# A change to a kernel

A Trainium2 kernel in raw Bass. Each change is traced through the code before it is run; then its result is given, and at the end why.

## The inputs

From the reference program:

~~~python
D_MODEL = 2048
BATCH = 1
SEQ = 256
DEPTH = 1
D_MIX = D_MODEL
DA_WIDTH = D_MIX // 2
DA_HEADS = 8
DA_V_DIM = DA_WIDTH // DA_HEADS
DA_HEAD_DIM = DA_V_DIM // 2
HG_WIDTH = D_MIX - DA_WIDTH
HG_HEADS = 8
HG_V_DIM = HG_WIDTH // HG_HEADS
HG_K_DIM = 128
HG_KEY_WIDTH = HG_HEADS * HG_K_DIM
HG_CHUNK = 64
SPLIT_SIZES = (DA_WIDTH, DA_WIDTH, DA_WIDTH, HG_KEY_WIDTH, HG_KEY_WIDTH, HG_WIDTH, HG_WIDTH)
D_IN = sum(SPLIT_SIZES)
Q_BLOCK = 128
NUM_BUCKETS = 32
MAX_DISTANCE = 128
N_MEM = 256
MEM_HEADS = 4
MEM_HEAD_DIM = D_MODEL // MEM_HEADS
D_FF = 5632
CONV_WIDTH = 3
EPS = 1e-6
CHUNK = 64
HEAD_DIM = 128
D_MIX_2 = D_MODEL
W_A = 6 * HEAD_DIM
W_B = 6 * HEAD_DIM
N_POOL_GROUPS = 4
POOL_WINDOWS = (2, 4, 8, 16)
G_C = HEAD_DIM
W_C = N_POOL_GROUPS * G_C
D_IN_TOT = 3 * W_A + 2 * W_B + W_C
K_SHORT = 3
K_CONFORMER = 31
K_FFN = 3
RMS_EPS = 1e-6
LN_EPS = 1e-5
_drawn_inputs = setup_inputs
def setup_inputs(seed=0):
    out = dict(first_inputs(seed))
    for name, value in second_inputs(seed + 1).items():
        if name != "x":
            out[name + "_2"] = value
    return out
def setup_inputs(seed=0):
    import zlib
    import numpy as np
    out = dict(_drawn_inputs(seed))
    spreads = {}
    factors = {'lam_q1': 8.0,
     'norm_mem_w': 4.077,
     'mem_kv_norm_w': 2.868,
     'conv_b': 3.121,
     'conv_b_bias_2': 6.047,
     'ln_b_bias_2': 8.0,
     'conv_ffn_bias_2': 7.009}
    for name, (base, spread) in spreads.items():
        noise = np.random.default_rng([zlib.crc32(name.encode()), seed]).standard_normal(out[name].shape)
        drawn = base * np.exp(spread * noise) if base else spread * noise
        out[name] = __import__('jax').numpy.asarray(drawn.astype(out[name].dtype))
    for name, factor in factors.items():
        out[name] = (out[name] * factor).astype(out[name].dtype)
    return out
~~~

## The kernel

This version passes the check below. Parts that the changes do not touch are left out, as marked.

~~~python
import concourse.bass as bass
from concourse import mybir
from contextlib import ExitStack, contextmanager
F32 = mybir.dt.float32
F32R = mybir.dt.float32r
U32 = mybir.dt.uint32
ALU = mybir.AluOpType
ACT = mybir.ActivationFunctionType
AX = mybir.AxisListType.X
P = 128
TOK = 256
DM = 2048
KT = DM // P
FF = 5632
FT = FF // P
HEADS = 8
CH = 64
NCHK = TOK // CH
MH = 4
MHT = KT // MH
CONF_TAPS = 31
WB = 768
SLOTS = 4
CW = 1024
BANK = 512
# ... lines 26 to 28 left out
BIAS_SCALE = 8.0
# ... lines 30 to 32 left out
UPAD = 2
PPAD = 16
GPAD = CONF_TAPS - 1
GEMMS = [
# ... lines 37 to 45 stand in the diff
def plan():
    found, chunk, block = {}, 0, 0
    evac = {"act": 0, "dve": 0, "x": 0}
    for name, tiles, blocks, kt, token_major, reader in GEMMS:
        g = Gemm()
        g.name, g.tiles, g.blocks, g.kt, g.token_major, g.reader = name, tiles, blocks, kt, token_major, reader
        g.chunks = kt * tiles // 8
        g.first_chunk = chunk
        g.first_block = block
        g.banks = tiles // 2
        g.first_evac = evac[reader]
        g.before = found[GEMMS[len(found) - 1][0]] if found else None
        chunk += g.chunks * blocks
        block += blocks
        evac[reader] += g.banks * blocks
        g.end_chunk = chunk
        g.end_evac = evac[reader]
        found[name] = g
    return found, chunk
# ... lines 65 to 71 stand in the diff
    ("pool", 2, False), ("gated", 1, True), ("conf", 3, False), ("gated_on", 2, True), ("up_2", 8, False), ("down_2", FT, True),
]
def group_plan():
    ready, src, r, s = {}, {}, 0, 0
    for name, n, by_dve in GROUPS:
        ready[name], src[name] = r, s
# ... lines 78 to 89 left out
PCOL = {}
NPAR = 0
for _name, _n in PARAMS:
    PCOL[_name] = NPAR
# ... lines 94 to 102 left out
def spread(ap, n):
    dims = [list(d) for d in ap.ap]
    return bass.AP(ap.tensor, ap.offset, [dims[0], [0, n]] + dims[1:])
# ... lines 106 to 108 left out
LEVELS, CARRY, NHG = 0, 7 * P, 7 * P + TOK
class Steps:
    def __init__(self, eng, sem, count=0):
        self.eng, self.sem, self.n, self.off = eng, sem, count, 0
    def inc(self, ins):
        ins.then_inc(self.sem, 1)
        self.n += 1
        return self.n + self.off
    def wait(self, value=None):
        self.eng.wait_ge(self.sem, self.n + self.off if value is None else value)
    @contextmanager
    def loop(self, reg, passes, per):
        start = self.n
        self.off = reg * per
        yield
        assert self.n - start == per, (self.n - start, per)
        self.off = 0
        self.n = start + passes * per
def build(nc, A):
    GM, NCHUNK = plan()
    READY, SRC = group_plan()
    SUM_BANK = sum_banks(GM)
    ctx = ExitStack()
    with ctx:
        at = [16512]
        def place(name, shape, dt=F32, offset=None):
            size = 4
            for d in shape[1:]:
                size *= d
            where = at[0] if offset is None else offset
            if offset is None:
                at[0] += (size + 31) // 32 * 32
            return nc.alloc_sbuf_tensor_at(name, shape, dt, offset=where)
        def sem(name):
            return ctx.enter_context(nc.semaphore(name))
        raw = place("raw", [P, SLOTS, CW])
        w_hi = place("w_hi", [P, SLOTS, CW], F32R)
        w_lo = place("w_lo", [P, SLOTS, CW], F32R)
# ... lines 147 to 154 stand in the diff
        relb = place("relb", [P, HEADS])
        decay = place("decay", [P, HEADS, NCHK])
        w_pair = place("w_pair", [P, 2, KT])
        rstd = place("rstd", [P, 2, TOK])
        arena = at[0]
        end = 229344
        room = end - arena
        KB = 1024
        def inside(name, shape, offset, dt=F32):
            size = 4
            for d in shape[1:]:
                size *= d
            assert offset + size <= room, (name, offset, size, room)
            return place(name, shape, dt, offset=arena + offset)
# ... lines 169 to 176 left out
        bias = inside("bias", [P, HEADS, TOK], 56 * KB)
# ... lines 178 to 193 left out
        r_b = place("r_b", [P, HEADS, TOK], offset=x_at + 8 * KB)
        state = inside("state", [P, 3, HEADS, P], 24 * KB)
        mem_x = inside("mem_x", [P, KT, TOK], 0)
        mq = inside("mq", [P, KT, TOK], 0)
        mk = inside("mk", [P, KT, TOK], 16 * KB)
# ... lines 199 to 209 stand in the diff
        acc = inside("acc", [P, 6, TOK], 39 * KB)
        ub = inside("ub", [P, 2, 2, TOK], 45 * KB)
        ua = inside("ua", [P, 3, 2, TOK], 49 * KB)
        cvp = inside("cvp", [P, 2, UPAD + TOK], 55 * KB)
        ya = inside("ya", [P, 2, TOK], 58 * KB)
        px = inside("px", [P, 4, PPAD + TOK], 60 * KB)
        pa = inside("pa", [P, 4, PPAD + TOK], 65 * KB)
        pb = inside("pb", [P, 4, PPAD + TOK], 70 * KB)
        pw = inside("pw", [P, 4, P], 75 * KB)
        lnz = inside("lnz", [P, 6, TOK], 77 * KB)
        yres = place("yres", [P, KT, TOK], F32, offset=op_at)
        ps = ctx.enter_context(nc.psum_tensor("ps", [P, 8, BANK], F32))
        rel_dram = nc.dram_tensor("rel_dram", [HEADS, NREL], F32, kind="Internal").ap()
        def pc(name, i=0, n=1):
            return par[:, PCOL[name] + i:PCOL[name] + i + n]
        def cc(name, i=0, n=P):
            return con[:, CCOL[name] + i:CCOL[name] + i + n]
        ident, ones = cc("ident"), cc("ones")
        raw_loaded = [sem(f"raw_loaded{i}") for i in range(SLOTS)]
        params_loaded, consts_loaded, x_loaded = sem("params_loaded"), sem("consts_loaded"), sem("x_loaded")
        mem_loaded, pool_w_loaded = sem("mem_loaded"), sem("pool_w_loaded")
        table_loaded, rel_stored, rel_loaded = sem("table_loaded"), sem("rel_stored"), sem("rel_loaded")
        hi_rounded, chunk_split, chunk_used = sem("hi_rounded"), sem("chunk_split"), sem("chunk_used")
        act_evac, dve_evac, x_updated = sem("act_evac"), sem("dve_evac"), sem("x_updated")
# ... lines 234 to 236 left out
        operand_src, operand_hi, operand_ready = sem("operand_src"), sem("operand_hi"), sem("operand_ready")
        std_ready = sem("std_ready")
        dve_steps, act_steps = sem("dve_steps"), sem("act_steps")
        rel_sum, rel_copied, bias_flipped, bias_made = (sem(n) for n in ("rel_sum", "rel_copied", "bias_flipped", "bias_made"))
        lam_summed, lam_exped, lb_shifted, lb_exped = (sem(n) for n in ("lam_summed", "lam_exped", "lb_shifted", "lb_exped"))
        logits_done, negmax_done, probs_done, attn_done = (sem(n) for n in ("logits_done", "negmax_done", "probs_done", "attn_done"))
        attn_turned, attn_t_done, av_done, da_copied = (sem(n) for n in ("attn_turned", "attn_t_done", "av_done", "da_copied"))
        head_sq, head_mean, head_rstd = sem("head_sq"), sem("head_mean"), sem("head_rstd")
        gate_act, forget_made, log_made, cum_made = (sem(n) for n in ("gate_act", "forget_made", "log_made", "cum_made"))
        cum_exp, kdec_exp, kdec_made = sem("cum_exp"), sem("kdec_exp"), sem("kdec_made")
        kdec_turned, kdec_t_done, diff_made, diff_exp = (sem(n) for n in ("kdec_turned", "kdec_t_done", "diff_made", "diff_exp"))
        level_in, level_mm, level_kept = sem("level_in"), sem("level_mm"), sem("level_kept")
# ... lines 249 to 255 stand in the diff
        shared_ready, stored = sem("shared_ready"), sem("stored")
        shared_added, kk_ready, x_reloaded = sem("shared_added"), sem("kk_ready"), sem("x_reloaded")
        block = ctx.enter_context(nc.Block())
        def attention_steps(slots):
            return {k: t for t, k in enumerate(slots)}
        HOSTS = ("hg_i", 0), ("hg_fm", 0), ("hg_fm", 1), ("hg_fm", 2)
        HOST_PE = [3, 5, 7, 9, 11, 13, 15]
        HOST_EW = [c + 2 for c in HOST_PE]
        def results(parity, i):
            return ps[:, 4 * parity + i].rearrange("p (a t) -> p a t", a=2)
        def run_product(eng, g, split, piece, first=None, extra=None, also=None, slots=None, loops=()):
# ... lines 267 to 284 left out
            last = g.blocks - 1 if extra or also else g.blocks
            pairs = (last - 1) // 2
            if pairs < 2 or also:
                pairs = 0
            if pairs:
                par0 = (g.first_block + 1) % 2
                with eng.Fori(0, pairs) as m:
                    with ExitStack() as inner:
                        for steps, count in loops:
                            inner.enter_context(steps.loop(m, pairs, 2 * count))
                        for d in range(2):
# ... lines 296 to 301 stand in the diff
                for i in ([k - SLOTS] if at is None else at.get(k, ())):
                    piece(last, i, parity)
            return go
        def by_slot(fn, k0, pairs):
            def go(k):
                if 0 <= k - k0 < len(pairs):
                    fn(pairs[k - k0])
            return go
        def both(*fns):
            def go(k):
                for fn in fns:
                    fn(k)
            return go
        def at_slot(slot, fn):
            def go(k):
                if k == slot:
                    fn()
            return go
# ... lines 320 to 328 left out
        LN_BANKS = (3, 7)
        @block.sync
        def _(sp):
# ... lines 332 to 341 stand in the diff
            pool.dma_start(con[:, :], A["consts"]).then_inc(consts_loaded, 16)
            pool.dma_start(lam_in[:, :, :], A["lam"].partition_broadcast(P)).then_inc(consts_loaded, 16)
            pool.dma_start(relb[0:33, :], A["rel_bias"]).then_inc(table_loaded, 16)
            pool.dma_start(onehot[:, :], A["onehot"]).then_inc(table_loaded, 16)
            pool.dma_start(flip[:, :], A["flip"]).then_inc(table_loaded, 16)
# ... lines 347 to 417 left out
        def _(act):
            steps = Steps(act, act_steps)
            def split(u, s):
                act.wait_ge(raw_loaded[s], 16 * u + 16)
                if not isinstance(u, int) or u > 0:
                    act.wait_ge(chunk_used, SLOTS * u + (s - SLOTS + 1))
                nc.scalar.activation(w_hi[:, s], raw[:, s], ACT.Copy).then_inc(hi_rounded, 1)
            def read_out(ins):
                ins.then_inc(act_evac, 1)
            def block_done(g, b):
                act.wait_ge(chunk_used, g.first_chunk + g.chunks * b + g.chunks)
# ... lines 429 to 431 left out
                def piece(b, i, parity):
                    if i == 0:
                        block_done(g, b)
                        act.wait_ge(root_ready, STD_END[slot])
                    read_out(nc.scalar.activation(dst(b, i), ps[:, 4 * parity + i], ACT.Copy,
                                                  scale=small[:, 56 + 2 * slot + i // 2:57 + 2 * slot + i // 2]))
                return piece
            def root(n, by_token=False):
                act.wait_ge(sum_done, n + 1)
                slot = STATS[n][1]
                nc.scalar.activation(rstd[:, slot], ps[:, SUM_BANK[n], 0:TOK], ACT.Sqrt, scale=1.0 / DM, bias=cc("eps", 0, 1)).then_inc(std_ready, 1)
                if by_token:
                    nc.scalar.activation(small[:, 56 + 2 * slot:58 + 2 * slot], ps[:, SUM_BANK[n], TOK:TOK + 2], ACT.Sqrt,
                                         scale=1.0 / DM, bias=cc("eps", 0, 1)).then_inc(std_ready, 1)
# ... lines 446 to 581 left out
            def memory_attention(turn, t):
# ... lines 583 to 589 left out
                if 2 <= t < 6:
# ... lines 591 to 595 left out
                    nc.scalar.activation(mp_t[:, h % 2, :, qb * P:(qb + 1) * P],
                                         ps[:, bank0 + 1, 0:TOK].rearrange("p (k t) -> p k t", k=2), ACT.Copy).then_inc(mp_t_done, 1)
                if t in (4, 6):
                    for j in range(2):
                        q = 2 * (2 * turn + (t - 4) // 2) + j
                        act.wait_ge(mpv_done, q + 1)
                        nc.scalar.activation(op_hi[:, 2 * q:2 * q + 2], ps[:, bank0 + 2 + j].rearrange("p (a t) -> p a t", a=2), ACT.Copy).then_inc(operand_hi, 1)
            run_product(act, GM["mem_q"], split, nothing,
                        both(tail(GM["mem_v"], mv_out, PAIRS_AT_ONCE), by_slot(mq_pair, SLOTS, range(4, 8)), at_slot(14, lambda: root(2))),
# ... lines 605 to 626 stand in the diff
                nc.scalar.activation(rstd[:, 1], rstd[:, 1], ACT.Sqrt, scale=1.0 / DM, bias=cc("eps", 0, 1)).then_inc(std_ready, 1)
            def conf_gate(b):
                act.wait_ge(dve_evac, GM["conf"].first_evac + 2 * b + 2)
                nc.scalar.activation(ub[:, 1], ub[:, 1], ACT.Sigmoid).then_inc(conf_gated, 1)
            def beside_conf(b, k):
                if (b, k) == (1, 6):
# ... lines 633 to 639 stand in the diff
                    if tap == 1:
                        act.wait_ge(conf_used, 3)
                    if tap > 4:
                        act.wait_ge(shared_added, tap - 4)
                    for e in range(2):
                        ins = nc.scalar.activation(hbuf[:, tap % 4, e], glu[:, 4 + e, tap:tap + TOK], ACT.Copy, scale=pc("conv_b_w_2", 6 * tap + 4 + e))
                    ins.then_inc(shared_ready, 1)
# ... lines 647 to 682 left out
            def take_y(g):
                def piece(b, i, parity):
                    if i == 0:
                        block_done(g, b)
                    read_out(nc.scalar.activation(yres[:, 8 * b + 2 * i:8 * b + 2 * i + 2], results(parity, i), ACT.Copy))
                return piece
            def last_y(g, turn):
                piece, parity = take_y(g), (g.first_block + 1) % 2
                block_done(g, 1)
                for i in range(4):
                    nc.scalar.activation(hbuf[:, i], results(parity, i), ACT.Square).then_inc(y_squared, 1)
                for i in range(4):
                    piece(1, i, parity)
                root(5 + 2 * turn)
            y_slots = {SLOTS + i: (i,) for i in range(4)}
            run_product(act, GM["out_2"], split, take_y(GM["out_2"]), at_slot(6, lambda: gated_hi(2)), slots=y_slots)
# ... lines 699 to 707 stand in the diff
            steps = Steps(dve, dve_steps)
            upd = Steps(dve, x_updated)
            STT = nc.vector.scalar_tensor_tensor
            TT = nc.vector.tensor_tensor
            TS = nc.vector.tensor_scalar
            def split(u, s):
                dve.wait_ge(hi_rounded, SLOTS * u + (s + 1))
                TT(w_lo[:, s], raw[:, s], w_hi[:, s].bitcast(F32), ALU.subtract).then_inc(chunk_split, 1)
            def nothing(b, i, parity):
                pass
            def block_done(g, b):
                dve.wait_ge(chunk_used, g.first_chunk + g.chunks * b + g.chunks)
            def add_to_x(g):
                def piece(b, i, parity):
                    if i == 0:
                        block_done(g, b)
                    t = x[:, 8 * b + 2 * i:8 * b + 2 * i + 2]
                    upd.inc(TT(t, results(parity, i), t, ALU.add))
                return piece
            def scale_out(dst, parity, i, slot):
                TT(dst, results(parity, i), spread(rstd[:, slot], 2), ALU.mult).then_inc(dve_evac, 1)
            def take(g, dst, slot):
                def piece(b, i, parity):
                    if i == 0:
                        block_done(g, b)
                    scale_out(dst(b, i), parity, i, slot)
                return piece
            def inverse_root(n, by_token=False):
                slot = STATS[n][1]
                dve.wait_ge(std_ready, STD_END[n] - (1 if n == 4 else 0))
                nc.vector.reciprocal(rstd[:, slot], rstd[:, slot]).then_inc(root_ready, 1)
                if by_token:
                    nc.vector.reciprocal(small[:, 56 + 2 * slot:58 + 2 * slot], small[:, 56 + 2 * slot:58 + 2 * slot]).then_inc(root_ready, 1)
                dve.wait_ge(root_ready, STD_END[n] - (1 if n == 4 else 0))
# ... lines 742 to 896 left out
            def keep(level):
                dve.wait_ge(level_mm, level + 1)
                if level:
                    dve.wait_ge(level_kept, level)
                else:
                    steps.wait(cleared)
                mask = hg_con[:, LEVELS + level * P:LEVELS + (level + 1) * P].bitcast(U32)
                (nc.vector.copy_predicated(r_h[:, :, :].rearrange("p h t -> p (h t)").rearrange("p (n t) -> p n t", t=P), spread(mask, 2 * HEADS),
                                                    ps[:, 4 * (level % 2):4 * (level % 2) + 4].rearrange("p b t -> p (b t)").rearrange("p (n t) -> p n t", t=P))).then_inc(level_kept, 1)
# ... lines 906 to 965 left out
            def memory_attention(turn, t):
# ... lines 967 to 981 left out
                if t in (4, 6):
                    for j in range(2):
                        q = 2 * (2 * turn + (t - 4) // 2) + j
                        rest_of(op_hi[:, 2 * q:2 * q + 2], op_lo[:, 2 * q:2 * q + 2], ps[:, bank0 + 2 + j].rearrange("p (a t) -> p a t", a=2), READY["mem_o"] + q)
            mq_out = take(GM["mem_q"], lambda b, i: mq[:, 8 * b + 2 * i:8 * b + 2 * i + 2], 0)
            run_product(dve, GM["mem_q"], split, mq_out, slots=PAIRS_AT_ONCE,
                        first=both(by_slot(mq_pair, SLOTS, range(4, 8)), at_slot(15, lambda: inverse_root(2))),
                        extra=lambda k: memory_attention(0, HOST_EW.index(k)) if k in HOST_EW else None)
# ... lines 990 to 1046 stand in the diff
                steps.wait()
                TT(rstd[:, 1], rstd[:, 1], ps[:, SUM_BANK[4], TOK:2 * TOK], ALU.mult).then_inc(second_square, 1)
                dve.wait_ge(std_ready, STD_END[4])
                nc.vector.reciprocal(rstd[:, 1], rstd[:, 1]).then_inc(root_ready, 1)
                dve.wait_ge(root_ready, STD_END[4])
                steps.inc(TT(rstd[:, 1], rstd[:, 1], rstd[:, 0], ALU.mult))
                steps.wait()
# ... lines 1054 to 1092 left out
            def beside_conf(b, k):
                if (b, k) == (1, 6):
                    two_roots()
                if (b, k) in CONF_AT:
                    conf_out(b - 1)
                if (b, k - 1) in CONF_AT:
                    conf_glu(b - 1)
# ... lines 1100 to 1106 stand in the diff
                             lambda k: some_taps(4) if k > 6 else None))
            pad = lambda buf, lo, back: buf[:, lo:4, PPAD - back:PPAD - back + TOK]
            def window_sums(n):
                src, dst = (px, pa, pb, pa)[n], (pa, pb, pa, pb)[n]
                steps.inc(TT(pad(dst, n, 0), pad(src, n, 0), pad(src, n, 1 << n), ALU.add))
                steps.wait()
# ... lines 1113 to 1215 left out
            add_norm = y_to_x("norm_mix_post_2")
            upd.wait()
            inverse_root(5)
            for j in range(5):
                if j < 4:
# ... lines 1221 to 1231 stand in the diff
                add_norm(j)
        @block.tensor
        def _(pe):
            def mm(out, lhsT, rhs, start, stop):
                return nc.tensor.matmul(out, lhsT, rhs, start=start, stop=stop, skip_group_check=True)
            evacs = {"act": act_evac, "dve": dve_evac, "x": x_updated}
            order = [(g, b) for g in GM.values() for b in range(g.blocks)]
            def product(g, hi, lo, ready, at=None):
                def one(b, parity):
# ... lines 1241 to 1246 left out
                    for c in range(g.chunks):
# ... lines 1248 to 1266 left out
                        else:
                            for j in range(8):
# ... lines 1269 to 1273 left out
                                last = mm(out, w_lo[:, s, cs], hi[:, k], False, k == g.kt - 1)
                        last.then_inc(chunk_used, 1)
                peeled = min(2, g.blocks)
                for b in range(peeled):
                    one(b, (g.first_block + b) % 2)
                pairs = (g.blocks - peeled) // 2
                if pairs < 2:
                    pairs = 0
                if pairs:
                    with pe.Fori(0, pairs) as m:
                        for d in range(2):
# ... lines 1285 to 1290 stand in the diff
                for e in range(2):
                    last = mm(ps[:, bank, 0:TOK], ones, sumsq[:, e], e == 0, e == 1)
                if by_token:
                    for half in range(2):
                        for e in range(2):
                            last = mm(ps[:, bank, TOK + half:TOK + half + 1], sumsq[:, e, half * P:(half + 1) * P], ones[:, 0:1], e == 0, e == 1)
                if weighted:
                    for e in range(2):
                        last = mm(ps[:, bank, TOK:2 * TOK], ones, sumsq_w[:, e], e == 0, e == 1)
                last.then_inc(sum_done, 1)
            def beside(n, by_token=False, more=None):
                def at(b, c):
                    if isinstance(b, int):
                        if (b, c) == (0, 12):
                            sums(n, by_token)
                        if (b, c) == (1, 0):
                            pe.wait_ge(std_ready, STD_END[n])
                        if more:
                            more(b, c)
                return at
# ... lines 1311 to 1478 left out
            def beside_mem_o(b, c):
                if (b, c) == (0, 0):
                    pe.wait_ge(operand_ready, READY["mem_o"] + 4)
                if b == 0 and c in MEM_PE:
                    memory_attention(1, MEM_PE.index(c))
# ... lines 1484 to 1491 stand in the diff
                for n in range(4):
                    last = mm(ps[:, 3 + 4 * (n // 2), (n % 2) * TOK:(n % 2 + 1) * TOK], pw[:, n], (pa if n % 2 == 0 else pb)[:, n, PPAD:PPAD + TOK], True, True)
                last.then_inc(pool_mixed, 1)
            def ln_sums(src, bank, done):
                for i in range(6):
                    last = mm(ps[:, bank, 0:TOK], ones, src[:, i], i == 0, i == 5)
                last.then_inc(done, 1)
            def beside_conf(b, c):
# ... lines 1500 to 1523 left out
            def last_sums(n, turn):
                pe.wait_ge(sums_ready, n + 1)
                bank = SUM_BANK[n]
                for e in range(2):
                    mm(ps[:, bank, 0:TOK], ones, sumsq[:, e], e == 0, False)
                for i in range(4):
                    pe.wait_ge(y_squared, 4 * turn + i + 1)
                    for e in range(2):
# ... lines 1532 to 1538 stand in the diff
    k, n = w.shape
    return w.reshape(k // P, P, n).transpose(1, 0, 2).reshape(P, -1, CW).transpose(1, 0, 2)
def _columns(v):
    return v.reshape(-1, P).T
# ... lines 1543 to 1579 left out
    weights = [_tiles(part(i)) for i in (0, 1, 2, 5, 4, 3, 6)]
    blocks = lambda w: [_tiles(w[:, i:i + CW]) for i in range(0, w.shape[1], CW)]
    def halves(w):
        return [_tiles(np.concatenate([w[:, i:i + 512], w[:, FF + i:FF + i + 512]], axis=1)) for i in range(0, FF, 512)]
    weights += blocks(a["w_out"][0]) + blocks(w_kv) + blocks(a["w_mq"][0]) + blocks(a["w_mo"][0])
    weights += halves(a["w_up"][0]) + blocks(a["w_down"][0])
    conf, pool = 3 * WB, 5 * WB
# ... lines 1587 to 1609 left out
    feed, A = {}, {}
    for n, v in arrays.items():
        feed[f"in_{n}"] = np.ascontiguousarray(v)
        A[n] = nc.dram_tensor(f"in_{n}", v.shape, mybir.dt.from_np(v.dtype), kind="ExternalInput").ap()
# ... lines 1614 to 1618 left out
~~~

## The check

Each version is built for the chip and then run in the instruction-level simulator with its race detector on. The run must end, and the outputs must be finite and agree with the reference within bounds. A version can fail by a data race, a semaphore race, a deadlock, NaN or inf, wrong values, a read of memory that it has not written, or a refusal by the build. The simulator fills memory that was never written with NaN and refuses most reads of bytes that still belong to an earlier tile.

## Change 1, to the kernel above

~~~diff
--- before.py
+++ after.py
@@ -37,9 +37,9 @@
     ("da_fm", 8, 2, KT, False, "dve"), ("da_v", 8, 1, KT, True, "act"), ("hg_i", 8, 1, KT, True, "act"),
     ("hg_fm", 8, 3, KT, False, "dve"), ("out", 8, 2, KT, False, "x"), ("mem_k", 8, 2, KT, False, "dve"),
     ("mem_v", 8, 2, KT, True, "act"), ("mem_q", 8, 2, KT, False, "dve"), ("mem_o", 8, 2, KT, False, "x"),
-    ("up", 8, 11, KT, False, "dve"), ("down", 8, 2, FT, False, "x"), ("conf", 4, 3, KT, False, "dve"),
+    ("up", 4, 22, KT, False, "dve"), ("down", 4, 4, FT, False, "x"), ("conf", 4, 3, KT, False, "dve"),
     ("pool", 4, 1, KT, False, "dve"), ("gated", 6, 3, KT, False, "dve"), ("out_2", 8, 2, KT, False, "act"),
-    ("up_2", 8, 11, KT, False, "dve"), ("down_2", 8, 2, FT, False, "act"),
+    ("up_2", 4, 22, KT, False, "dve"), ("down_2", 8, 2, FT, False, "act"),
 ]
 class Gemm:
     pass
@@ -65,7 +65,7 @@
 STATS = [("da_fm", 0), ("mem_k", 1), ("mem_q", 0), ("up", 1), ("conf", 0), ("up_2", 0), ("up_2", 1), ("down_2", 0)]
 STD_END = [2, 4, 5, 6, 8, 9, 10, 11]
 def sum_banks(gemms):
-    return [3 + 4 * ((gemms[name].first_block + (n not in (5, 7))) % 2) for n, (name, _) in enumerate(STATS)]
+    return [3 + 4 * ((gemms[name].first_block + (n not in (3, 5, 6, 7))) % 2) for n, (name, _) in enumerate(STATS)]
 GROUPS = [
     ("in", 8, False), ("mix_a", 4, True), ("mix_h", 4, True), ("mem", 8, False), ("mem_q", 8, False),
     ("mem_o", 8, False), ("up", 8, False), ("down", FT, True), ("in_2", 8, False),
@@ -147,8 +147,8 @@
         x_at = at[0]
         x = place("x_res", [P, KT, TOK])
         op_at = at[0]
-        op_hi = place("op_hi", [P, KT, TOK], F32R)
-        op_lo = place("op_lo", [P, KT, TOK], F32R)
+        op = place("op", [P, KT, 2, TOK], F32R)
+        op_hi, op_lo = op[:, :, 0], op[:, :, 1]
         par = place("par", [P, NPAR])
         con = place("con", [P, NCON])
         small = place("small", [P, 64])
@@ -199,11 +199,11 @@
         mv = inside("mv", [P, 2, DM], 32 * KB)
         mp = inside("mp", [P, 2, TOK], 48 * KB)
         mp_t = inside("mp_t", [P, 2, 2, TOK], 50 * KB)
-        g_hi = inside("g_hi", [P, FT, TOK], 0, F32R)
-        g_lo = inside("g_lo", [P, FT, TOK], FT * KB, F32R)
-        up = inside("up_s", [P, 8, UPAD + TOK], 2 * FT * KB)
-        cg = inside("cg", [P, 2, TOK], 2 * FT * KB + 32 * (UPAD + TOK))
-        cv = inside("cv", [P, 2, TOK], 2 * FT * KB + 32 * (UPAD + TOK) + 2 * KB)
+        gu = inside("g", [P, FT, 2, TOK], 0, F32R)
+        g_hi, g_lo = gu[:, :, 0], gu[:, :, 1]
+        up = inside("up_s", [P, 4, UPAD + TOK], 2 * FT * KB)
+        cg = inside("cg", [P, 4, TOK], 2 * FT * KB + 16 * (UPAD + TOK))
+        cv = inside("cv", [P, 4, TOK], 2 * FT * KB + 16 * (UPAD + TOK) + 4 * KB)
         y_hi = inside("y_hi", [P, KT, TOK], 0, F32R)
         y_lo = inside("y_lo", [P, KT, TOK], 16 * KB, F32R)
         glu = inside("glu", [P, 6, GPAD + TOK], 32 * KB)
@@ -249,7 +249,8 @@
         outer_done, state_made, rec_done, rec_copied = (sem(n) for n in ("outer_done", "state_made", "rec_done", "rec_copied"))
         mlogits_done, mneg_done, mprobs_done, mnormed = (sem(n) for n in ("mlogits_done", "mneg_done", "mprobs_done", "mnormed"))
         mturned, mp_t_done, mpv_done = sem("mturned"), sem("mp_t_done"), sem("mpv_done")
-        conv_read, gate_ready, silu_done = sem("conv_read"), sem("gate_ready"), sem("silu_done")
+        conv_read, silu_done = sem("conv_read"), sem("silu_done")
+        first_kept, up_scaled, tap_made = sem("first_kept"), sem("up_scaled"), sem("tap_made")
         conf_used, pool_made, pool_mixed = (sem(n) for n in ("conf_used", "pool_made", "pool_mixed"))
         ln_src, ln_mean, ln_centred, ln_sq, ln_var, ln_std, ln_scaled, ln_read = (
             sem(n) for n in ("ln_src", "ln_mean", "ln_centred", "ln_sq", "ln_var", "ln_std", "ln_scaled", "ln_read"))
@@ -296,6 +297,37 @@
                             one(2 * m + (1 + d), (par0 + d) % 2)
             for b in range(1 + 2 * pairs, g.blocks):
                 one(b, (g.first_block + b) % 2)
+        def run_halves(eng, g, split, pieces, first, extra=None, loops=()):
+            def one(b, parity, before=None):
+                static = isinstance(b, int)
+                for k in range(SLOTS, g.chunks + SLOTS):
+                    if static:
+                        split(*divmod(g.first_chunk + g.chunks * b + k, SLOTS))
+                    else:
+                        split(g.first_chunk // SLOTS + g.chunks // SLOTS * b + k // SLOTS, k % SLOTS)
+                    if static and b == 0:
+                        first(k)
+                    else:
+                        pieces(*(divmod(b - 1, 2) if static else before), k, 1 - parity)
+                    if extra and static and b == g.blocks - 1:
+                        extra(k)
+            pairs = (g.blocks - 2) // 2 if loops is not None else 0
+            for b in range(2):
+                one(b, (g.first_block + b) % 2)
+            if pairs:
+                with eng.Fori(0, pairs) as m:
+                    with ExitStack() as inner:
+                        for steps, count in loops:
+                            inner.enter_context(steps.loop(m, pairs, 2 * count))
+                        for d in range(2):
+                            one(2 * m + (2 + d), (g.first_block + d) % 2, (m + d, 1 - d))
+            for b in range(2 + 2 * pairs, g.blocks):
+                one(b, (g.first_block + b) % 2)
+        def last_pieces(g, pieces):
+            return lambda k: pieces(g.blocks // 2 - 1, 1, k, (g.first_block + g.blocks - 1) % 2) if k < SLOTS + 8 else None
+        def two_sums(parity, i, n=2):
+            banks = ps[:, 4 * parity + 2 * i:4 * parity + 2 * i + n]
+            return banks[:, :, 0:TOK], banks[:, :, TOK:2 * TOK]
         def tail(g, piece, at=None):
             last, parity = g.blocks - 1, (g.first_block + g.blocks - 1) % 2
             def go(k):
@@ -332,10 +364,29 @@
             sp.dma_start(x[:, :, :], A["x"]).then_inc(x_loaded, 16)
             for s in range(SLOTS):
                 sp.dma_start(raw[:, s], A["weights"][s]).then_inc(raw_loaded[s], 16)
-            with sp.Fori(1, NCHUNK // SLOTS) as i:
-                for s in range(SLOTS):
-                    sp.wait_ge(chunk_split, SLOTS * i + s - (SLOTS - 1))
-                    sp.dma_start(raw[:, s], A["weights"][SLOTS * i + s]).then_inc(raw_loaded[s], 16)
+            def whole_chunks(first, end):
+                with sp.Fori(first // SLOTS, end // SLOTS) as i:
+                    for s in range(SLOTS):
+                        sp.wait_ge(chunk_split, SLOTS * i + s - (SLOTS - 1))
+                        sp.dma_start(raw[:, s], A["weights"][SLOTS * i + s]).then_inc(raw_loaded[s], 16)
+            columns = A["weights"].rearrange("c p w -> p c w")
+            def half_blocks(g):
+                with sp.Fori(0, g.blocks // 2) as i:
+                    for h in range(2):
+                        for c in range(g.chunks):
+                            n = g.chunks * h + c
+                            s = n % SLOTS
+                            two = columns[:, bass.ds(g.first_chunk + 2 * g.chunks * i + 2 * c, 2)]
+                            src = two[:, :, h * 512:(h + 1) * 512]
+                            dst = raw[:, s].rearrange("p (c w) -> p c w", c=2)
+                            sp.wait_ge(chunk_split, g.first_chunk + 2 * g.chunks * i + (n - (SLOTS - 1)))
+                            sp.dma_start(dst, src).then_inc(raw_loaded[s], 16)
+            whole_chunks(SLOTS, GM["up"].first_chunk)
+            half_blocks(GM["up"])
+            half_blocks(GM["down"])
+            whole_chunks(GM["down"].end_chunk, GM["up_2"].first_chunk)
+            half_blocks(GM["up_2"])
+            whole_chunks(GM["up_2"].end_chunk, NCHUNK)
         @block.gpsimd
         def _(pool):
             pool.dma_start(par[:, :], A["params"]).then_inc(params_loaded, 16)
@@ -605,22 +656,48 @@
                         extra=lambda k: memory_attention(0, HOST_EW.index(k)) if k in HOST_EW else None)
             run_product(act, GM["mem_o"], split, nothing, lambda k: memory_attention(1, MEM_EW.index(k)) if k in MEM_EW else None,
                         extra=by_slot(up_pair, 12, range(4)))
-            def feed_forward(g, gd, turn):
+            def feed_forward(g, gd, turn, n, w, bname):
                 q0, s0 = READY[gd.name], SRC[gd.name]
-                def piece(b, i, parity):
-                    if 1 <= i < 5:
-                        p = i - 1
-                        act.wait_ge(gate_ready, turn * 4 * g.blocks + 4 * b + p + 1)
-                        nc.scalar.activation(cg[:, p % 2], cg[:, p % 2], ACT.Silu).then_inc(silu_done, 1)
-                    if 2 <= i < 6:
-                        p = i - 2
-                        act.wait_ge(operand_src, s0 + 4 * b + p + 1)
-                        nc.scalar.activation(g_hi[:, bass.ds(4 * b + p, 1)], cv[:, bass.ds(p % 2, 1)], ACT.Copy).then_inc(operand_hi, 1)
-                return piece
-            gate = feed_forward(GM["up"], GM["down"], 0)
-            ffn_slots = {SLOTS + 2 * i: (i,) for i in range(6)}
-            run_product(act, GM["up"], split, gate, both(by_slot(up_pair, SLOTS, range(4, 8)), at_slot(14, lambda: root(3))), slots=ffn_slots)
-            run_product(act, GM["down"], split, nothing, tail(GM["up"], gate, ffn_slots), extra=by_slot(in_2_pair, 12, range(4)))
+                read0 = turn * (g.blocks + 1) + 1
+                def keep(b, kind, parity):
+                    block_done(g, 2 * b + kind)
+                    act.wait_ge(conv_read, read0 + 2 * b + kind)
+                    first, _ = two_sums(parity, 0, 4)
+                    nc.scalar.activation(up[:, :, UPAD:UPAD + TOK], first, ACT.Copy).then_inc(first_kept, 1)
+                def taps(b, kind):
+                    buf = (cg, cv)[kind]
+                    act.wait_ge(up_scaled, turn * g.blocks + 2 * b + kind + 1)
+                    if kind == 0:
+                        act.wait_ge(operand_src, s0 + 4 * b)
+                    else:
+                        act.wait_ge(operand_ready, q0 + 4 * b)
+                    for t in range(4):
+                        ins = nc.scalar.activation(buf[:, t], up[:, t, UPAD:UPAD + TOK], ACT.Identity,
+                                                   scale=par[:, bass.ds(PCOL[w] + 4 * FT + kind * FT + t + 4 * b, 1)],
+                                                   bias=par[:, bass.ds(PCOL[bname] + kind * FT + t + 4 * b, 1)])
+                    ins.then_inc(tap_made, 1)
+                def gate(b):
+                    act.wait_ge(conv_read, read0 + 2 * b + 1)
+                    nc.scalar.activation(cg[:, :], cg[:, :], ACT.Silu).then_inc(silu_done, 1)
+                def high(b):
+                    act.wait_ge(operand_src, s0 + 4 * b + 4)
+                    nc.scalar.activation(g_hi[:, bass.ds(4 * b, 4)], cv[:, :], ACT.Copy).then_inc(operand_hi, 4)
+                def pieces(b, kind, k, parity):
+                    at_first = isinstance(b, int) and b == 0 and kind == 0
+                    if k == 4:
+                        keep(b, kind, parity)
+                    if at_first and k == 6:
+                        root(n)
+                    if k == (8 if at_first else 7):
+                        taps(b, kind)
+                    if kind == 0 and k == (11 if at_first else 10):
+                        gate(b)
+                    if kind == 1 and k == 11:
+                        high(b)
+                return pieces
+            gate = feed_forward(GM["up"], GM["down"], 0, 3, "conv_w", "conv_b")
+            run_halves(act, GM["up"], split, gate, by_slot(up_pair, SLOTS, range(4, 8)))
+            run_halves(act, GM["down"], split, lambda b, kind, k, parity: None, last_pieces(GM["up"], gate), extra=by_slot(in_2_pair, 14, range(6)), loops=None)
             def two_roots():
                 root(4)
                 act.wait_ge(second_square, 1)
@@ -633,7 +710,7 @@
                     two_roots()
                 if (b, k) in CONF_AT:
                     conf_gate(b - 1)
-            run_product(act, GM["conf"], split, nothing, by_slot(in_2_pair, SLOTS + 1, range(4, 8)), also=beside_conf)
+            run_product(act, GM["conf"], split, nothing, by_slot(in_2_pair, SLOTS + 1, range(6, 8)), also=beside_conf)
             shared = list(range(1, CONF_TAPS))
             def shared_taps(n):
                 for tap in shared[:n]:
@@ -699,9 +776,9 @@
             last_y(GM["out_2"], 0)
             for j in range(4):
                 up_2_pair(j)
-            gate = feed_forward(GM["up_2"], GM["down_2"], 1)
-            run_product(act, GM["up_2"], split, gate, both(by_slot(up_2_pair, SLOTS, range(4, 8)), at_slot(14, lambda: root(6))), slots=ffn_slots)
-            run_product(act, GM["down_2"], split, take_y(GM["down_2"]), tail(GM["up_2"], gate, ffn_slots), slots=y_slots)
+            gate = feed_forward(GM["up_2"], GM["down_2"], 1, 6, "conv_ffn_w_2", "conv_ffn_bias_2")
+            run_halves(act, GM["up_2"], split, gate, by_slot(up_2_pair, SLOTS, range(4, 8)))
+            run_product(act, GM["down_2"], split, take_y(GM["down_2"]), last_pieces(GM["up_2"], gate), slots=y_slots)
             last_y(GM["down_2"], 1)
         @block.vector
         def _(dve):
@@ -990,57 +1067,75 @@
             run_product(dve, GM["mem_o"], split, add_to_x(GM["mem_o"]), slots=four,
                         first=both(tail(GM["mem_q"], mq_out, {4: (0, 1, 2, 3)}), lambda k: memory_attention(1, MEM_EW.index(k)) if k in MEM_EW else None),
                         extra=by_slot(up_pair, 12, range(4)))
-            def feed_forward(g, gd, turn, w, bname):
+            def feed_forward(g, gd, turn, n, w, bname):
                 q0 = READY[gd.name]
-                def col(name, tap, t, b):
-                    return par[:, bass.ds(PCOL[name] + tap * 2 * FT + t + 4 * b, 1)]
-                def piece(b, i, parity):
-                    if 2 <= i < 6:
-                        p = i - 2
-                        dve.wait_ge(operand_hi, q0 + 4 * b + p + 1)
-                        TT(g_lo[:, bass.ds(4 * b + p, 1)], cv[:, bass.ds(p % 2, 1)], g_hi[:, bass.ds(4 * b + p, 1)].bitcast(F32), ALU.subtract).then_inc(operand_ready, 1)
-                    if 1 <= i < 5:
-                        p = i - 1
-                        dve.wait_ge(silu_done, turn * 4 * g.blocks + 4 * b + p + 1)
-                        dve.wait_ge(conv_read, turn * (4 * g.blocks + 4) + 4 * b + p + 5)
-                        TT(cv[:, p % 2], cg[:, p % 2], cv[:, p % 2], ALU.mult).then_inc(operand_src, 1)
-                    if i < 2:
-                        if i == 0:
-                            block_done(g, b)
-                        dve.wait_ge(conv_read, turn * (4 * g.blocks + 4) + 4 * b + 2 * i + 2)
-                        for bank in (i, 2 + i):
-                            scale_out(up[:, 2 * bank:2 * bank + 2, UPAD:UPAD + TOK], parity, bank, 1)
-                    if i < 4:
-                        p = i
-                        dve.wait_ge(dve_evac, g.first_evac + 4 * b + 2 * (p // 2) + 2)
-                        tiles = ((cg, p, p), (cv, 4 + p, FT + p))
-                        dve.wait_ge(operand_ready, q0 + 4 * b + p - 1)
-                        ts = []
-                        for buf, s, c in tiles:
-                            ts.append(steps.inc(TS(buf[:, p % 2], up[:, s, 2:2 + TOK], col(w, 2, c, b), par[:, bass.ds(PCOL[bname] + c + 4 * b, 1)],
-                                                   ALU.mult, ALU.add)))
-                        for tap in (1, 0):
-                            for n, (buf, s, c) in enumerate(tiles):
-                                steps.wait(ts[n])
-                                ins = STT(buf[:, p % 2], up[:, s, tap:tap + TOK], col(w, tap, c, b), buf[:, p % 2], ALU.mult, ALU.add)
-                                if tap:
-                                    ts[n] = steps.inc(ins)
-                                elif n == 0:
-                                    ins.then_inc(gate_ready, 1)
-                                else:
-                                    ins.then_inc(conv_read, 1)
+                read0 = turn * (g.blocks + 1) + 1
+                def col(tap, kind, t, b):
+                    return par[:, bass.ds(PCOL[w] + (2 * tap + kind) * FT + t + 4 * b, 1)]
+                def gather(b, kind, parity):
+                    dve.wait_ge(first_kept, turn * g.blocks + 2 * b + kind + 1)
+                    _, second = two_sums(parity, 0, 4)
+                    TT(up[:, :, UPAD:UPAD + TOK], up[:, :, UPAD:UPAD + TOK], second, ALU.add).then_inc(dve_evac, 2)
+                def scale(b, kind):
+                    dve.wait_ge(dve_evac, g.first_evac + 4 * b + 2 * kind + 2)
+                    TT(up[:, :, UPAD:UPAD + TOK], up[:, :, UPAD:UPAD + TOK], spread(rstd[:, 1], 4), ALU.mult).then_inc(up_scaled, 1)
+                ts = {}
+                def conv(b, kind, tap):
+                    buf = (cg, cv)[kind]
+                    if tap:
+                        dve.wait_ge(tap_made, turn * g.blocks + 2 * b + kind + 1)
+                    for t in range(4):
+                        if tap == 0:
+                            steps.wait(ts[t])
+                        ins = STT(buf[:, t], up[:, t, tap:tap + TOK], col(tap, kind, t, b), buf[:, t], ALU.mult, ALU.add)
+                        if tap:
+                            ts[t] = steps.inc(ins)
+                        elif t == 3:
+                            ins.then_inc(conv_read, 1)
+                def product(b):
+                    dve.wait_ge(silu_done, turn * g.blocks // 2 + b + 1)
+                    dve.wait_ge(conv_read, read0 + 2 * b + 2)
+                    TT(cv[:, :], cg[:, :], cv[:, :], ALU.mult).then_inc(operand_src, 4)
+                def low(b):
+                    dve.wait_ge(operand_hi, q0 + 4 * b + 4)
+                    TT(g_lo[:, bass.ds(4 * b, 4)], cv[:, :], g_hi[:, bass.ds(4 * b, 4)].bitcast(F32), ALU.subtract).then_inc(operand_ready, 4)
+                def pieces(b, kind, k, parity):
+                    at_first = isinstance(b, int) and b == 0 and kind == 0
+                    if k == 5:
+                        gather(b, kind, parity)
+                    if at_first and k == 7:
+                        inverse_root(n)
+                    if k == (7 if at_first else 5):
+                        scale(b, kind)
+                    if k == (9 if at_first else 8):
+                        conv(b, kind, 1)
+                    if k == (10 if at_first else 9):
+                        conv(b, kind, 0)
+                    if kind == 1 and k == 10:
+                        product(b)
+                    if kind == 1 and k == 11:
+                        low(b)
                 def zeros():
                     dve.wait_ge(operand_ready, q0)
                     upd.wait()
-                    nc.vector.memset(up[:, :, 0:UPAD], 0.0).then_inc(conv_read, 4)
-                return piece, zeros
-            ffn_slots = {SLOTS + 2 * i: (i,) for i in range(6)}
-            conv, zeros = feed_forward(GM["up"], GM["down"], 0, "conv_w", "conv_b")
-            run_product(dve, GM["up"], split, conv, slots=ffn_slots, loops=((steps, 16),),
-                        first=both(tail(GM["mem_o"], add_to_x(GM["mem_o"]), four), by_slot(up_pair, SLOTS, range(4, 8)),
-                                   at_slot(9, zeros), at_slot(15, lambda: inverse_root(3))))
-            run_product(dve, GM["down"], split, add_to_x(GM["down"]), tail(GM["up"], conv, ffn_slots), slots=four,
-                        extra=by_slot(in_2_pair, 12, range(4)))
+                    nc.vector.memset(up[:, :, 0:UPAD], 0.0).then_inc(conv_read, 1)
+                return pieces, zeros
+            conv, zeros = feed_forward(GM["up"], GM["down"], 0, 3, "conv_w", "conv_b")
+            run_halves(dve, GM["up"], split, conv, both(tail(GM["mem_o"], add_to_x(GM["mem_o"]), four), by_slot(up_pair, SLOTS, range(4, 8)),
+                                                        at_slot(9, zeros)), loops=((steps, 4),))
+            def add_two(b, kind, k, parity):
+                if k not in (4, 5):
+                    return
+                i = k - 4
+                if i == 0:
+                    block_done(GM["down"], 2 * b + kind)
+                at = 8 * b + 4 * kind + 2 * i
+                t = x[:, at:at + 2]
+                first, second = two_sums(parity, i)
+                steps.inc(TT(t, first, t, ALU.add))
+                steps.wait()
+                upd.inc(TT(t, second, t, ALU.add))
+            run_halves(dve, GM["down"], split, add_two, last_pieces(GM["up"], conv), extra=by_slot(in_2_pair, 14, range(6)), loops=None)
             def two_roots():
                 inverse_root(4)
                 steps.inc(TT(rstd[:, 1], rstd[:, 0], rstd[:, 0], ALU.mult))
@@ -1100,7 +1195,7 @@
                 if (b == 1 and k > 9) or (b == 2 and k > 5):
                     some_taps(4)
             run_product(dve, GM["conf"], split, nothing, also=beside_conf,
-                        first=both(tail(GM["down"], add_to_x(GM["down"]), four), by_slot(in_2_pair, SLOTS + 1, range(4, 8)),
+                        first=both(last_pieces(GM["down"], add_two), by_slot(in_2_pair, SLOTS + 1, range(6, 8)),
                                    at_slot(10, margins)))
             run_product(dve, GM["pool"], split, nothing,
                         both(at_slot(SLOTS, lambda: conf_out(2)), at_slot(SLOTS + 1, lambda: conf_glu(2)), at_slot(SLOTS + 2, share_taps),
@@ -1221,11 +1316,10 @@
                     add_norm(j)
                 if j:
                     up_2_pair(j - 1)
-            conv, zeros = feed_forward(GM["up_2"], GM["down_2"], 1, "conv_ffn_w_2", "conv_ffn_bias_2")
-            run_product(dve, GM["up_2"], split, conv, slots=ffn_slots, loops=((steps, 16),),
-                        first=both(by_slot(add_norm, SLOTS, range(4, 8)), by_slot(up_2_pair, SLOTS + 1, range(4, 8)),
-                                   at_slot(9, zeros), at_slot(15, lambda: inverse_root(6))))
-            run_product(dve, GM["down_2"], split, nothing, tail(GM["up_2"], conv, ffn_slots))
+            conv, zeros = feed_forward(GM["up_2"], GM["down_2"], 1, 6, "conv_ffn_w_2", "conv_ffn_bias_2")
+            run_halves(dve, GM["up_2"], split, conv, both(by_slot(add_norm, SLOTS, range(4, 8)), by_slot(up_2_pair, SLOTS + 1, range(4, 8)),
+                                                          at_slot(9, zeros)), loops=((steps, 4),))
+            run_product(dve, GM["down_2"], split, nothing, last_pieces(GM["up_2"], conv))
             add_norm = y_to_x("norm_ffn_post_2")
             inverse_root(7)
             for j in range(8):
@@ -1285,6 +1379,34 @@
                             one(2 * m + (peeled + d), (g.first_block + peeled + d) % 2)
                 for b in range(peeled + 2 * pairs, g.blocks):
                     one(b, (g.first_block + b) % 2)
+            def product_halves(g, both, ready, at=None, peeled=2):
+                def one(b, parity):
+                    static = isinstance(b, int)
+                    if static:
+                        past, pb_ = order[g.first_block + b - 2]
+                        pe.wait_ge(evacs[past.reader], past.first_evac + past.banks * (pb_ + 1))
+                    else:
+                        pe.wait_ge(evacs[g.reader], g.first_evac + g.banks * b - g.banks)
+                    for c in range(g.chunks):
+                        if at and static:
+                            at(b, c)
+                        s = (g.first_chunk + g.chunks * b + c) % SLOTS if static else c % SLOTS
+                        pe.wait_ge(chunk_split, g.first_chunk + g.chunks * b + (c + 1))
+                        if static and b == 0:
+                            pe.wait_ge(operand_ready, ready(2 * c + 1))
+                        for j in range(8):
+                            k, t = divmod(8 * c + j, 4)
+                            cs = slice(j * P, (j + 1) * P)
+                            mm(ps[:, 4 * parity + t], w_hi[:, s, cs], both[:, k].rearrange("p a t -> p (a t)"), k == 0, False)
+                            last = mm(ps[:, 4 * parity + t, TOK:2 * TOK], w_lo[:, s, cs], both[:, k, 0], False, k == g.kt - 1)
+                        last.then_inc(chunk_used, 1)
+                for b in range(peeled):
+                    one(b, (g.first_block + b) % 2)
+                pairs = (g.blocks - peeled) // 2
+                if pairs:
+                    with pe.Fori(0, pairs) as m:
+                        for d in range(2):
+                            one(2 * m + (peeled + d), (g.first_block + peeled + d) % 2)
             def sums(n, by_token=False, weighted=False):
                 pe.wait_ge(sums_ready, n + 1)
                 bank = SUM_BANK[n]
@@ -1484,8 +1606,16 @@
             product(GM["mem_q"], op_hi, op_lo, halves("mem_q"), beside(2, more=beside_mem_q))
             product(GM["mem_o"], op_hi, op_lo, halves("mem_o"), beside_mem_o)
             each = lambda stage: (lambda k: READY[stage] + k + 1)
-            product(GM["up"], op_hi, op_lo, halves("up"), beside(3))
-            product(GM["down"], g_hi, g_lo, each("down"))
+            def beside_up(g, n):
+                def at(b, c):
+                    if (b, c) == (1, 4):
+                        pe.wait_ge(dve_evac, g.first_evac + g.banks)
+                        sums(n)
+                    if (b, c) == (2, 0):
+                        pe.wait_ge(std_ready, STD_END[n])
+                return at
+            product_halves(GM["up"], op, halves("up"), beside_up(GM["up"], 3), 4)
+            product_halves(GM["down"], gu, each("down"), None, 4)
             def pool_mix():
                 pe.wait_ge(pool_made, 1)
                 pe.wait_ge(pool_w_loaded, 16)
@@ -1532,7 +1662,7 @@
                         last = mm(ps[:, bank, 0:TOK], ones, hbuf[:, i, e], False, i == 3 and e == 1)
                 last.then_inc(sum_done, 1)
             last_sums(5, 0)
-            product(GM["up_2"], op_hi, op_lo, halves("up_2"), beside(6))
+            product_halves(GM["up_2"], op, halves("up_2"), beside_up(GM["up_2"], 6), 4)
             product(GM["down_2"], g_hi, g_lo, each("down_2"))
             last_sums(7, 1)
 def _tiles(w):
~~~

### Trace

1. Hunks in order.
- GEMMS: `up`, `up_2` become 4 tiles × 22 blocks; `down` 4 × 4.
- `sum_banks`: entries 3 and 6 take the parity of their own first block.
- `op_hi`/`op_lo` become interleaved views of one `op` at `op_at`; `g_hi`/`g_lo` likewise of `gu`; `up`, `cg`, `cv` are reshaped.
- Semaphores `first_kept`, `up_scaled`, `tap_made` come in; `gate_ready` goes.
- `run_halves`, `last_pieces`, `two_sums` are added.
- sync: `half_blocks` loads half-width weight columns.
- ACT: `keep`, `taps`, `gate`, `high`; `in_2_pair` slots move.
- DVE: `gather`, `scale`, `conv`, `product`, `low`, `add_two`; the same slots move.
- PE: `product_halves`, `beside_up`.

2. Plan. `up` has 16·4/8 = 8 chunks × 22 = 176, as 16 × 11 had. `down` has 22 × 4 = 88, as 44 × 2 had. Evacuations are 2·22 = 44 and 2·4 = 8, as before. First blocks are up 17, down 39, conf 43, pool 46, gated 47, out_2 50, up_2 52, down_2 74. First chunks are up 272, down 448, conf 536, up_2 636, the ones named here all multiples of 4. The counts agree.

3. Sum banks. `up`: 3+4·(17%2) = 7. Block 17 has parity 1 and writes banks 4–7. Does the sum clobber its results? At (1,4) PE runs `pe.wait_ge(dve_evac, g.first_evac + g.banks)`, met by `gather(0,0)` with `then_inc(dve_evac, 2)`, and `gather` waited `first_kept`. Both readers are finished. Block 2 returns to bank 7 after `pe.wait_ge(std_ready, STD_END[n])` at (2,0). For `up_2` the same holds with bank 3. Conf moves to bank 3; its blocks write only the first two banks of a parity. The waits around `LN_BANKS` are in lines left out, so nothing is concluded there.

4. Could the sum point deadlock? During block 1 at slot k, ACT and DVE split relative chunk 8+k. ACT k=4: split 12 needs `chunk_used` 9, then `keep` needs `conv_read` 1, given by `zeros`. DVE k=5: split 13, `gather`. PE before chunk 12 waits for that gather; split 13 needs only 10 used. ACT k=6: split 14 needs 11 used, then `root`. DVE k=7: split 15 needs ACT's split 15, after `root`, with 12 used. PE has chunks 8–11 done, so 12 is met. `inverse_root` and `scale` follow, then `taps` at ACT k=8, where split 16 needs 13 used, after the sums. `conv` is at DVE k=9 and 10, `gate` at ACT k=11. No cycle.

5. Feed-forward counts. `read0` is 1 in turn 0. `keep(b, kind)` waits 1+2b+kind, which is the zeros plus 2b+kind finished convs. Turn 0 ends at 1+22 = 23; the zeros of turn 1 make 24 = `1*(22+1)+1`. `silu_done` uses 22//2 = 11 per turn. `conv` makes 4 `steps` increments per block, 8 per pair, and `loops` gives 2·4 = 8. `taps(b,0)` overwrites `cg` after `operand_src` s0+4b, which is `product(b-1)`. `taps(b,1)` overwrites `cv` after `operand_ready` q0+4b, which is `low(b-1)`. Middle b=5, last b=10 (operand_src s0+44) follow. `conv` tap 0 waits `ts[t]`, set one slot earlier in the same block. These close.

6. Weights. Trip i, n=0: slot 0 waits for first+16i−3 splits, so the previous occupant n−4 is split. With `down`, 44 DMAs per trip keep `s = n % SLOTS` aligned. A chunk then holds two k tiles × 512 columns, and PE takes `k, t = divmod(8 * c + j, 4)`: for c=1, j=5, k=3, t=1, the second half of the slot. It matches. The bank sums w_hi·hi | w_hi·lo in its two halves, then adds w_lo·hi to the second. `start` comes once, over all 512 columns. `two_sums` returns both halves.

7. `add_two`: two `upd` increments per block, 8 in all. The first add is waited by `steps.wait()` before the second. `in_2_pair` 0–5 in the last `down` block need x tiles 0–11, updated by blocks 0–2. Closed.

8. Space. `gu` still ends at 88 KB; `up_s` is 4·258·4 = 4128 bytes, `cg` and `cv` 4096 each: 12320 against 8256+4096 = 12352 before. Fine.

9. Aliases of the interleaved `op`. The unchanged line is `yres = place("yres", [P, KT, TOK], F32, offset=op_at)`, so yres tile i is at `op_at` + i KB, in 16 KB. Formerly op_hi tile k was also at k KB, so pair j's high part covered yres tiles 2j and 2j+1 only, and op_lo lay beyond yres. Now op_hi tile k is at 2k KB and op_lo tile k at 2k+1 KB. Pair j (tiles 2j, 2j+1) covers yres tiles 4j to 4j+3.

10. Is yres live when `up_2` pairs are written? `take_y` stores the `out_2` results to `yres`, and DVE consumes them through `add_norm(j)`, pair by pair: `if j < 4: add_norm(j)`, `if j: up_2_pair(j - 1)`, then `by_slot(add_norm, SLOTS, range(4, 8))`. The bodies of `y_to_x` and `up_2_pair` are left out; their names, the eight calls each and the operand array given to `product_halves(GM["up_2"], op, ...)` fix what they read and write.
 DVE order: add_norm(0), add_norm(1), pair 0, add_norm(2), pair 1, add_norm(3), pair 2, pair 3, then add_norm(4). Pair 1 fills yres tiles 4–7, but tiles 6 and 7 belong to add_norm(3). Pair 2 fills tiles 8–11 before add_norm(4) reads 8 and 9. The old residual-branch values are gone.

11. Is it also unordered? ACT runs `for j in range(4): up_2_pair(j)`, supplying the high parts as x tiles become ready. Pair 0 needs x tiles 0 and 1, i.e. add_norm(0). It writes op_hi tiles 0 and 1 at 0 and 2 KB, and 2 KB is yres tile 2, read by add_norm(1). Formerly pair 0 ended at 2 KB, so a wait on add_norm(0) was sufficient. Nothing printed makes ACT wait for add_norm(1), and DVE issues add_norm(1) before its own half of pair 0. ACT's write and DVE's read are on separate engines; the Trainium skill's architecture page says engines run in parallel and are ordered only by semaphores. This is a race over SBUF bytes.

12. Other yres use: `take_y` for `out_2` overwrites `op` after gated has finished with it, and `out_2` reads y_hi/y_lo; `down_2` reads gu, with `op` idle. Those are safe.

13. Weighing. The feed-forward rewrite itself closes. The fault is the unchanged `yres` alias under the new interleaving. Wrong values would follow on any schedule, but the first meeting is ACT's high write to yres tile 2 against DVE's add_norm(1) read, which the race detector should report during the run, before outputs are compared. The forecast is a data race, with wrong values as the alternative if a wait in the omitted helpers covers that pair.

Verdict before the run: it fails with a data race (chance of passing: 6 in 100).

### Result

The version failed with a data race.

~~~text
RaceCondition: Single-core race (core 0)
WRITE(op_53) without proper synchronization with prior op READ(yres_113) which is DVE instruction #1527, but this WRITE is only synchronized with DVE instructions through #1526.
Prior Instruction I-6715 : DVE TensorScalarPtr out=[dt.float32@hbuf_64_set+512:[[2048, 128], [1, 256]]] in=[dt.float32@yres_113_set+512:[[4096, 128], [1, 256]], dt.float32@par_54_set+98:[[1092, 128], [1, 1]], dt.float32@rstd_60_set:[[512, 128], [1, 256]]] op0=AluOpType.mult reverse0=False op1=AluOpType.mult reverse1=False apply_transpose=False is_tensor_scalar_addr=False is_scalar_tensor_tensor=True is_tensor_tensor_scan=False negate_second_output=False  update:S[dve_steps]++1
Current Instruction I-3617 : ACT Activation out=[dt.float32r@op_53_set+512:[[8192, 128], [1, 256]]] in=[dt.float32@x_res_52_set+256:[[4096, 128], [1, 256]], 0, dt.float32@par_54_set+113:[[1092, 128], [1, 1]], 0] func=ActivationFunctionType.Copy  update:S[operand_hi]++1
~~~

## Trying a fix

Steps 9 and 11 already found it: ACT #I-3617 writes `op` at element 512, 2 KiB, which `yres` tile 2 owns while DVE #I-6715, of add_norm(1), still reads it. A repair must put each `yres` tile on the bytes of the same `op_hi` tile; moving `yres` elsewhere needs unproven space.

~~~diff
--- before.py
+++ after.py
@@ -218,5 +218,5 @@
         pw = inside("pw", [P, 4, P], 75 * KB)
         lnz = inside("lnz", [P, 6, TOK], 77 * KB)
-        yres = place("yres", [P, KT, TOK], F32, offset=op_at)
+        yres = place("yres", [P, KT, 2, TOK], F32, offset=op_at)[:, :, 0]
         ps = ctx.enter_context(nc.psum_tensor("ps", [P, 8, BANK], F32))
         rel_dram = nc.dram_tensor("rel_dram", [HEADS, NREL], F32, kind="Internal").ap()
~~~

Tile i of `yres` now starts 2i KiB after `op_at`, exactly where `op_hi` tile i starts, and never touches `op_lo`. Pair j again covers only the tiles of add_norm(j), so the old waits suffice. The allocation is 32 KiB, the size of `op`, so no neighbour is reached. The risks are a left-out use that needs contiguous `yres` tiles, and a fault in the second feed-forward or in `down_2` that the race hid. Both look small, since the first turn ran. Chance of passing: 86 in 100.

The patched version passed the check.

The run confirms that giving `yres` the stride of `op_hi` clears the race and that the outputs agree; the patched version was not run on a chip. The patch cures the fault: it adds no wait and gives up no part of the change or overlap, and `yres` now spans 32 KiB, all inside `op`. Placing the read in add_norm(1), and calling the old waits sufficient, were guesses at the left-out `y_to_x` and `up_2_pair`. The "must" in the try is too strong: finishing every `add_norm` before the first `up_2_pair`, with a wait for ACT, would also keep the y values; that was not run.

## Why change 1 failed

Bytes that one engine reads may be overwritten by another only after a semaphore that covers the read: the race detector applies this, and the Trainium skill's architecture page says that engines run in parallel and meet only through semaphores. Before the change, equal packing let a wait on one pair's normalization, likely in left-out lines, cover its bytes. A chip could be harmed too: y values could be overwritten before use (not run).

The trace in hindsight. The forecast was right. Step 11 decided it and named the exact pair of tiles; step 9 supplied the arithmetic. The counts hold on recount: 22 × 8 = 176 chunks, `down` at block 39 and chunk 448, 12320 bytes against 12352.

Steps 10 and 11 rested on the left-out bodies of `y_to_x` and `up_2_pair`. The message settles that ACT lacked the wait. Step 12's "Those are safe" rested partly on left-out `gated` lines; the later pass raises nothing against it there. The wrong values that step 13 expects on any schedule were not observed, since the run stopped at the race. That second effect has the same cause, and the patched version lacks it because each of its `yres` tiles shares bytes only with the `op_hi` tile of the same number and avoids `op_lo`.

To carry over. When a change re-strides a buffer, recompute tile by tile every other tensor placed at the same offset. Check that each write comes after the last use of the old values on its bytes, and that a wait or an explicit drain, old or new, orders it so.
